# A change to a kernel

A Trainium2 kernel in raw Bass. Each change is traced through the code before it is run; then its result is given, and at the end why.

## The inputs

From the reference program:

~~~python
D_MODEL = 1024
BATCH = 1
SEQ = 256
DEPTH = 2
GRID_W = 64
CTX_LEN = 256
HEAD_DIM = 64
N_SLOTS = D_MODEL // HEAD_DIM
CONV_CH = D_MODEL // 2
CONV_W = 3
NA_HEADS = N_SLOTS // 2
NA_ROWS = 8
NA_COLS = 16
SWA_HEADS = N_SLOTS // 2
SWA_KV_HEADS = max(1, SWA_HEADS // 4)
SWA_WINDOW = 128
BLOCK = 128
DIFF_HEADS = N_SLOTS // 4
D_FF = 256 * math.ceil(8 * D_MODEL / 3 / 256)
N_EXPERTS = 8
TOP_K = 2
D_FF_EXPERT = D_FF // 2
ROPE_THETA = 10000.0
EPS = 1e-6
NEG = -1e30
N_EVEN = (DEPTH + 1) // 2
N_ODD = DEPTH // 2
NA_W = NA_HEADS * HEAD_DIM
EV_Q = 3 * CONV_CH + NA_W
EV_KV = 2 * NA_W
EV_OUT = CONV_CH + NA_W
C_Q = SWA_HEADS * HEAD_DIM
C_KV = SWA_KV_HEADS * HEAD_DIM
D_QK = DIFF_HEADS * 2 * HEAD_DIM
D_V = DIFF_HEADS * 2 * HEAD_DIM
OD_Q = C_Q + D_QK
OD_KV = 2 * C_KV + D_QK + D_V
OD_OUT = C_Q + D_V
NORM_EPS = 1e-6
D_FF_2 = 2816
CONV_CH_2 = 1024
CONV_WIDTH = 31
SSM_D_INNER = 1024
SSM_HEAD_DIM = 64
SSM_HEADS = SSM_D_INNER // SSM_HEAD_DIM
SSM_GROUPS = 2
def setup_inputs(seed=0):
    out = dict(first_inputs(seed))
    for name, value in second_inputs(seed + 1).items():
        if name != "x":
            out[name + "_2"] = value
    return out
def setup_inputs(seed=0):
    import zlib
    import numpy as np
    out = dict(_drawn_inputs(seed))
    spreads = {}
    factors = {'ev_q_g': 8.0,
     'ev_k_g': 8.0,
     'ev_rpb': 8.0,
     'od_cq_g': 8.0,
     'od_ck_g': 8.0,
     'od_sink': 8.0,
     'od_dq_g': 6.592,
     'od_dk_g': 3.808,
     'od_lam_q1': 2.892,
     'od_lam_k2': 4.086,
     'od_subln_g': 3.364,
     'conv_dw_b_2': 2.708,
     'conv_ln_b_2': 5.211,
     'ssm_conv_b_2': 3.173}
    for name, (base, spread) in spreads.items():
        noise = np.random.default_rng([zlib.crc32(name.encode()), seed]).standard_normal(out[name].shape)
        drawn = base * np.exp(spread * noise) if base else spread * noise
        out[name] = jnp.asarray(drawn.astype(out[name].dtype))
    for name, factor in factors.items():
        out[name] = (out[name] * factor).astype(out[name].dtype)
    return out
~~~

## The kernel

This version passes the check below. Parts that the changes do not touch are left out, as marked.

~~~python
from contextlib import ExitStack
import concourse.bass as bass
from concourse import mybir
import numpy as np
F32 = mybir.dt.float32
F32R = mybir.dt.float32r
ACT = mybir.ActivationFunctionType
ALU = mybir.AluOpType
AX = mybir.AxisListType
P = 128
TOK = 256
NT = TOK // P
D = 1024
KD = D // P
N = 512
HD = 64
# ... lines 17 to 21 left out
EXPERTS = 8
# ... lines 23 to 29 left out
        self.turn = None
# ... lines 31 to 35 left out
def twice(count, ahead):
    if count.turn is None:
        return 2 * count.n + ahead
    return count.turn * (2 * count.per) + (2 * count.n + ahead)
# ... lines 40 to 51 left out
        self.eng, self.sem, self.plan, self.key, self.n = eng, sem, plan, key, 0
    def put(self, ins, name=None):
        ins.then_inc(self.sem, 1)
        self.n += 1
        for each in name if isinstance(name, tuple) else (name,):
            if each:
                self.plan["new"][each] = (self.key, self.n)
        return ins
    def link(self, ins, name=None):
        self.put(ins, name)
        self.eng.wait_ge(self.sem, self.n)
# ... lines 63 to 66 left out
    after = (i[:, None] > i[None, :]) * 1.0
# ... lines 68 to 73 left out
    before = np.broadcast_to((e[None, :] < e[:, None]).reshape(1, -1) * 1.0, (P, EXPERTS * EXPERTS))
    iota = np.broadcast_to(np.arange(TOK + 1) * 1.0, (P, TOK + 1))
    base = np.concatenate([ident, upto, after, lat, ctx, before, pick, iota], 1)
# ... lines 77 to 97 left out
def program(nc, a, out, plan):
# ... lines 99 to 102 left out
    def sem(name):
        if name not in sems:
            sems[name] = ctx.enter_context(nc.semaphore(name))
        return sems[name]
# ... lines 107 to 114 left out
    xhi = sb("xhi", [P, KD, TOK], F32R)
    xlo = sb("xlo", [P, KD, TOK], F32R)
    tmp = sb("tmp", [P, NT, D])
# ... lines 118 to 122 left out
    ident, upto, after = kb[:, 0:P], kb[:, P:2 * P], kb[:, 2 * P:3 * P]
    pick_lat, pick_ctx = kb[:, 3 * P:4 * P], kb[:, 4 * P:5 * P]
    before = kb[:, 5 * P:5 * P + 64]
# ... lines 126 to 133 left out
    negm = sb("negm", [P, 64])
    den = sb("den", [P, 64])
    mhalf = sb("mhalf", [P, 96])
    few = sb("few", [P, 16])
    seed, epsc, onec, sublng, lame = few[:, 0:2], few[:, 2:3], few[:, 3:4], few[:, 4:5], few[:, 5:9]
# ... lines 139 to 161 left out
    R_E = region("e", p=([P, 2, NT, 6 * N], F32), qT=([P, 4, 2 * TOK], F32), kT=([P, 4, 2 * TOK], F32),
# ... lines 163 to 175 left out
    R_M = region("m", hhi=([P, FT, TOK], F32R), hlo=([P, FT, TOK], F32R), xmhi=([P, NT, D], F32R),
# ... lines 177 to 181 left out
    QKV = 4608
    R_A = region("a", p=([P, NT, QKV], F32), qT=([P, 12, TOK], F32), kT=([P, 12, TOK], F32),
                 dist=([P, NT, TOK], F32R), dil=([P, 3, NT, TOK], F32R), slope=([P, 8, P], F32R),
                 one=([P, P], F32R))
    psum = [ctx.enter_context(nc.psum_tensor(f"bank{i}", [P, N], F32)) for i in range(8)]
# ... lines 187 to 226 left out
        def after(self, name):
            if not plan["dry"]:
                key, n = old[name]
                self.eng.wait_ge(sem(f"{key}_done"), n)
# ... lines 231 to 233 left out
    class Split:
# ... lines 235 to 243 left out
        def half(self, j):
            if self.r.turn is None and self.r.n >= self.total:
                return
            slot, s = self.r.n % RAWS, (2 * self.r.n + j) % 4
            rows, n = 2, N
            if self.r.turn is None and self.r.n in self.shapes:
                rows, n = self.shapes[self.r.n][j], self.shapes[self.r.n][2]
            part, whole = raw[slot][:, 2 * j:2 * j + rows, 0:n], whi[s][:, 0:rows, 0:n]
            if self.high:
                halved = self.r.turn is None and self.r.n == self.halved
                if halved and j == 0:
                    self.eng.wait_ge(sem("first_half"), 16)
                if j == int(halved):
                    v = 16 * (self.r.n // RAWS + 1)
                    if self.r.turn is not None:
                        v = self.r.turn * (16 * self.r.per // RAWS) + v
                    self.eng.wait_ge(sem(f"raw_in{slot}"), v)
                if 2 * self.r.n + j >= 4:
                    self.eng.wait_ge(sem("w_used"), twice(self.r, j - 3))
                nc.scalar.activation(whole, part, ACT.Copy).then_inc(sem("w_hi"), 1)
            else:
                self.eng.wait_ge(sem("w_hi"), twice(self.r, j + 1))
                nc.vector.tensor_tensor(wlo[s][:, 0:rows, 0:n], part, whole.bitcast(F32), ALU.subtract)\
                    .then_inc(sem("w_lo"), 1)
        def step(self, between=None, urgent=False):
            ahead = self.until is None or self.r.n < self.until
            if ahead and not urgent:
                self.half(0)
            self.used.n += 1
            if between:
                self.eng.wait_ge(sem("w_used"), twice(self.used, 0))
                between()
            if ahead and urgent:
                self.half(0)
            if ahead:
                self.half(1)
                self.r.n += 1
            if self.beside:
                self.beside(self.steps)
                self.steps += 1
# ... lines 284 to 289 stand in the diff
                self.r.n += 1
        def first(self):
            self.until = None
# ... lines 293 to 296 left out
    class Use:
# ... lines 298 to 301 left out
        def between_tiles(self, work):
            self.amid = work
        def tile_by_tile(self, xh, xl, k0, kt, n, banks, start, stop, mark=None):
            cut = 1 if kt == 2 else 2
            for t, bank in enumerate(banks):
# ... lines 307 to 310 left out
                for j, (b0, b1) in enumerate(((0, cut), (cut, kt))):
                    s = (2 * self.r.n + j) % 4
                    if t == 0:
                        self.eng.wait_ge(sem("w_lo"), twice(self.r, j + 1))
# ... lines 315 to 320 left out
                    if t == len(banks) - 1:
                        ins.then_inc(sem("w_used"), 1)
# ... lines 323 to 325 left out
        def unit(self, xh, xl, k0, kt, n, banks, start, stop):
# ... lines 327 to 329 left out
            for j, (b0, b1) in enumerate(((0, cut), (cut, kt))):
                s = (2 * self.r.n + j) % 4
                self.eng.wait_ge(sem("w_lo"), twice(self.r, j + 1))
# ... lines 333 to 351 left out
                ins.then_inc(sem("w_used"), 1)
# ... lines 353 to 368 left out
                            ins.then_inc(sem("w_used"), 1)
# ... lines 370 to 438 left out
        def pair(self, n, former, also=None, later=None):
# ... lines 440 to 487 left out
        def pair(self, n, former, tile, roots=None):
# ... lines 489 to 501 left out
        def down(self, f, post=None):
# ... lines 503 to 542 left out
        def down(self, f, post=None):
# ... lines 544 to 568 left out
    row_root = lambda t: ss[:, 92 + t:93 + t]
    def dense(side, post=None, roots=None):
# ... lines 571 to 593 left out
        def after(self, *names):
            for name in names:
                if plan["dry"]:
                    continue
                key, n = old[name]
                self.eng.wait_ge(sem(f"{key}_done"), n)
    def blocks(cols_, order):
        return [b if isinstance(b, tuple) else (b, min(N, cols_ - b)) for b in (order or range(0, cols_, N))]
# ... lines 602 to 604 left out
    def project_load(ld, w, k, cols_, first=0, extra=None, order=None):
# ... lines 606 to 609 left out
    def project_pe(e, s, xs, cols_, tag, extra=None, order=None, by_tile=False):
        for i, (c, n) in enumerate(blocks(cols_, order)):
            if e.outs.n >= 3:
                e.eng.wait_ge(sem("out_done"), e.outs.n - 2)
            total = sum(k for _, _, k in xs)
            done = 0
            for xh, xl, k in xs:
                for k0 in range(0, k, 4):
                    banks = (G, U, O)[e.outs.n % 3]
                    if by_tile and c + N >= cols_ and done + 4 == total:
                        s.tile_by_tile(xh, xl, k0, 4, n, banks, done == 0, True, "tile_out")
                    else:
                        s.unit(xh, xl, k0, 4, n, banks, done == 0, done + 4 == total)
                    done += 4
            e.outs.n += 1
            if extra:
                extra(i)
    def project_act(e, s, k, cols_, to, extra=None, post=None, order=None, scale=None, roots=None, held=False):
        narrow_units(s, k, cols_, order)
        for i, (c, n) in enumerate(blocks(cols_, order)):
            banks = (G, U, O)[e.outs.n % 3]
            def take():
                if post:
                    post(c // N, banks)
                    e.eng.sem_inc(sem("out_done"), 1)
                    return
                if roots and i == 0:
                    roots()
                for t in range(NT):
                    ins = nc.scalar.activation(to(t, c, n), banks[t][:, 0:n], ACT.Copy,
                                               scale=scale(t) if scale else 1.0)
                ins.then_inc(sem("out_done"), 1)
            for u in range(k // P // 4):
                if post and c + N >= cols_ and u == k // P // 4 - 1:
# ... lines 644 to 661 stand in the diff
            if extra:
                extra(i)
    def tiled(dep, t):
        return dep + str(t) if dep.endswith(":h") else dep
    def rms_act(e, src, tag, *deps):
# ... lines 667 to 695 left out
        banks = norm_banks(e, norm_kind(tag))
# ... lines 697 to 716 left out
    def norm_dve(e, src, tag, to=None, between=None):
# ... lines 718 to 731 left out
        banks = norm_banks(e, norm_kind(tag))
# ... lines 733 to 748 left out
        banks = turn_banks(e, tag, posted)
# ... lines 750 to 756 left out
        for t, half in ahead:
# ... lines 758 to 765 left out
        s.needs[(0, 0)] = lambda: e.after(f"{tag}:x00")
        s.needs[(1, 0)] = second_tile
        s.needs[(0, 4)] = second_half
        s.needs[(1, 4)] = lambda: e.after(f"{tag}:x11")
    def raw_act(e, s, tag, of, gain_, posted):
        banks = turn_banks(e, tag, posted)
# ... lines 772 to 793 left out
        banks = turn_banks(e, tag, posted)
# ... lines 795 to 854 left out
        for n, (row, to) in enumerate(vec_sums(p)):
# ... lines 856 to 890 left out
        f.down(FF, also=lambda c, n: inside_ffn_pe(e, f, (FF1, IN_O0)[st], c, n))
# ... lines 892 to 922 left out
        e.eng.wait_ge(sem("out_done"), outs + c + 1)
# ... lines 924 to 933 left out
        e.eng.wait_ge(sem("out_done"), outs + c + 1)
# ... lines 935 to 943 left out
    def resid_dve(e, hh, tag, outs=None, banks=GATES):
        e.after(tag + ":gate")
        if outs is not None:
            e.eng.wait_ge(sem("out_done"), outs)
# ... lines 948 to 999 left out
    LATE = {(0, 0): ({0: [6], 1: [7], 2: [8], 3: [9]}, 4), (0, 1): ({0: [4], 1: [5], 2: [10], 3: [11]}, None)}
    late_rows = tmp[:, :, :].rearrange("p t d -> p (t d)")
    def late(l, st, chunk_, turn_=None):
        chunks, turn_at = LATE[l, st]
        def extra(i):
            for c in chunks.get(i, ()):
                chunk_(c)
            if turn_ and i == turn_at:
                turn_()
        return extra
# ... lines 1010 to 1020 left out
            e.eng.wait_ge(sem("out_done"), e.outs.n - 2)
# ... lines 1022 to 1040 left out
                e.eng.wait_ge(sem("out_done"), 2)
# ... lines 1042 to 1047 left out
        e.eng.wait_ge(sem("out_done"), 4)
# ... lines 1049 to 1052 left out
            e.eng.wait_ge(sem("out_done"), e.outs.n - 1)
# ... lines 1054 to 1056 left out
    def mod_chunk_act(e, s, c):
        bank = (G, U, O)[e.outs.n % 3][0]
        part, c0 = c // 2, c * N % D
        to = {0: mr[0:4, c0:c0 + N], 1: mr[0:4, D + c0:D + c0 + N], 2: gates[0:4, 0, c0:c0 + N],
              3: late_rows[0:4, c0:c0 + N], 4: late_rows[0:4, D + c0:D + c0 + N],
              5: gates[0:4, 1, c0:c0 + N]}[part]
        def take():
            nc.scalar.activation(to, bank[0:4, :], ACT.Copy).then_inc(sem("out_done"), 1)
        s.step()
        s.step(take)
        e.outs.n += 1
# ... lines 1068 to 1075 left out
    def first_norm_act(e, half):
        banks = norm_banks(e, "first")
        scale, shift = modulated(0, 0, 0)
# ... lines 1079 to 1087 left out
    def mod_columns_dve(e, i, gain, cols_, name, bank=None):
# ... lines 1089 to 1091 left out
        for st in range(2):
            e.link(nc.vector.scalar_tensor_tensor(out=scal[:, i, :, st], in0=mod[:, 2 * i + 1, :, st],
                                                  scalar=1.0, in1=gain, op0=ALU.add, op1=ALU.mult), name)
    def mod_dve(e, s):
        for n, c in enumerate(EARLY):
# ... lines 1097 to 1101 left out
                early_columns_dve(e, 0)
            elif n == 2:
# ... lines 1104 to 1109 stand in the diff
        got = EARLY_COLS[half][:, 0:32].rearrange("p (a k s) -> p a k s", a=2, s=2)
        for i in range(2):
            e.link(nc.vector.tensor_copy(mod[:, i, ks, :], got[:, i, ks, :]))
        for st in range(2):
# ... lines 1114 to 1121 left out
    class Early:
# ... lines 1123 to 1142 left out
        def cut_dve(self, e, s, r):
            e.after(f"{self.tag}:xe{r}")
            e.eng.wait_ge(sem("w_used"), twice(s.used, 0))
# ... lines 1146 to 1158 left out
    def scores_of(it, i):
        bank, n, adds = SC[i % 2], it["n"], it["adds"]
        ins = nc.tensor.matmul(bank[:, 0:n], it["q"], it["k"], start=True, stop=not adds)
        for j, (l_, r_) in enumerate(adds):
            ins = nc.tensor.matmul(bank[:, 0:r_.shape[-1]], l_, r_, start=False, stop=j == len(adds) - 1)
        return ins
# ... lines 1165 to 1169 left out
    def turned_over(it, u, row):
# ... lines 1171 to 1177 stand in the diff
        def scores(i):
            if ready:
                ready(e, i)
            if i >= 2:
                e.eng.wait_ge(sem("exp_done"), base + i - 1)
# ... lines 1183 to 1194 stand in the diff
                e.eng.wait_ge(sem("probT_done"), tb + i - 1)
            if turn:
                turn(e, i)
            turned_over(items[i], i, prob[i % 2]).then_inc(sem("prob_turned"), 1)
            if i >= 1:
                outputs(i - 1)
            if aside:
                aside(e, i)
        outputs(last - 1)
    def attn_dve(e, base, items, every=None, tb=None):
        tb = base if tb is None else tb
        def take(i):
            e.eng.wait_ge(sem("prob_turned"), tb + i + 1)
            if i >= 2:
                e.eng.wait_ge(sem("out_ready"), tb + i - 1)
            n = items[i]["n"]
            nc.vector.tensor_copy(probT[i % 2][:, 0:n], PT[i % 2][:, 0:n]).then_inc(sem("probT_done"), 1)
        for i, it in enumerate(items):
            e.eng.wait_ge(sem("scores"), base + i + 1)
            nc.vector.tensor_reduce(negm[:, i:i + 1], SC[i % 2][:, 0:it["n"]], AX.X, ALU.max, negate=True)\
                .then_inc(sem("max_done"), 1)
            if i >= 1:
                take(i - 1)
# ... lines 1218 to 1226 stand in the diff
            if i >= 2:
                e.eng.wait_ge(sem("prob_turned"), tb + i - 1)
            nc.scalar.activation(prob[i % 2][:, 0:it["n"]], SC[i % 2][:, 0:it["n"]], ACT.Exp,
                                 bias=negm[:, i:i + 1], accum_out=den[:, i:i + 1]).then_inc(sem("exp_done"), 1)
    def odd_first_pe(e, items):
# ... lines 1232 to 1234 left out
        for i in range(2):
            e.after(f"ckT{i}")
            scores_of(items[i], i).then_inc(sem("scores"), 1)
    def odd_attn_pe(e, s, base, items):
        last, place = len(items), odd_places(items)
        def scores(i):
            if i == FIRST_PAIR:
                e.after("dlT", "dkT")
            e.eng.wait_ge(sem("exp_done"), base + i - 1)
            scores_of(items[i], i).then_inc(sem("scores"), 1)
        def outputs(i):
# ... lines 1246 to 1248 left out
            product_of(items[i], place[i]).then_inc(sem("out_ready"), 1)
# ... lines 1250 to 1259 left out
        for i in range(last):
            if i + 2 < last:
                scores(i + 2)
            if i == 0:
                e.eng.wait_ge(sem("out_done"), e.outs.n)
            if i == last - 1:
                break
            if i in place:
                turn_over(i)
                if waiting is not None:
# ... lines 1270 to 1280 left out
            e.eng.wait_ge(sem("scores"), base + i + 1)
# ... lines 1282 to 1295 left out
                e.eng.wait_ge(sem("out_ready"), base + u - 1)
# ... lines 1297 to 1314 left out
    def paired(ap, half):
        return ap.rearrange("p (j s d) -> p j s d", s=2, d=HD)[:, :, half, :]
    def over(col_ap, heads, width):
        return col_ap.rearrange("p (h o) -> p h o", o=1).broadcast_to([P, heads, width])
    p_e, qT, kT, cT = R_E["p"], R_E["qT"], R_E["kT"], R_E["cT"]
# ... lines 1320 to 1326 left out
        items = []
# ... lines 1328 to 1342 left out
    EV_ORDER = [c * N for c in (3, 4, 0, 1, 2, 5)]
# ... lines 1344 to 1350 left out
    def even_pool(e):
# ... lines 1352 to 1356 left out
        for hd in range(NA_H):
            if hd >= 2:
                e.eng.wait_ge(sem("scores"), 2 * (hd - 1))
# ... lines 1360 to 1397 left out
    def even_ctx_dve(e, i, outs):
        if i < NT:
            if i == 0:
                e.eng.wait_ge(sem("out_done"), outs)
            gated_dve(e, 0, i)
        if i == 2:
# ... lines 1404 to 1411 stand in the diff
                e.after("convT0")
            for b in range(2 * (i - 17), 2 * (i - 17) + 2):
                conv_tile_dve(e, 0, b)
    def odd_zeros_dve(e, st):
        e.after(f"qT_ps{st}")
        e.link(nc.vector.memset(p_e[0:HD, st, :, 1536:2048], 0.0), f"odd zeros{st}")
    def even_lat_act(e, i, outs):
# ... lines 1419 to 1424 left out
        if i in (6, 7):
            if i == 6:
                e.eng.wait_ge(sem("out_done"), outs + 3)
            even_squares_act(e, 0, i - 6)
    def even_ctx_act(e, i, outs):
        if i == 4:
            even_q_out(e, 0, T)
        if i == 6:
            e.eng.wait_ge(sem("out_done"), outs + 3)
# ... lines 1434 to 1438 left out
        if i in (12, 16):
# ... lines 1440 to 1447 stand in the diff
                c = (b % 2) * TOK + t * P
                ins = nc.tensor.transpose(banks[b // 2][:, c:c + P], src(t)[:, at + b * P:at + b * P + P], ident)
        return ins
    def even_ctx_pe(e, i):
        rows_ = lambda st: lambda t: p_e[:, st, t, :]
# ... lines 1453 to 1464 left out
        if i == 4:
            e.after("convT0", "qk_e:1")
            e.put(turn_pairs(T, rows_(1), 2048), "kT_ps1")
            e.eng.wait_ge(sem("out_done"), e.outs.n - 1)
# ... lines 1469 to 1496 left out
    def conv_tile_dve(e, st, b, to=None, gate=None):
        to = xf if to is None else to
# ... lines 1499 to 1517 left out
        e.eng.wait_ge(sem("out_ready"), base + n_items)
# ... lines 1519 to 1526 left out
    def heads_out_pe(e, tag, rows_=lambda t: tmp[:, t, :]):
        e.after(tag + ":o")
        for b in range(4):
            for t in range(NT):
                c = (b % 2) * TOK + t * P
                ins = nc.tensor.transpose(psum[6 + b // 2][:, c:c + P], rows_(t)[:, b * P:b * P + P], ident)
        e.put(ins, tag + ":oT_ps")
# ... lines 1534 to 1554 left out
        s.needs[2] = between
# ... lines 1556 to 1571 left out
            ins.then_inc(sem("out_done"), 2)
# ... lines 1573 to 1581 left out
            e.eng.wait_ge(sem("out_done"), e.outs.n)
# ... lines 1583 to 1598 left out
        items = []
# ... lines 1600 to 1611 left out
        items = []
# ... lines 1613 to 1637 left out
        e.link(nc.vector.scalar_tensor_tensor(out=c, in0=c, scalar=lame[:, 0:1], in1=den[:, n - 1:n],
                                              op0=ALU.mult, op1=ALU.mult))
        own, other = rows4[(i - 1) % 4], rows4[i % 4]
        e.put(nc.vector.scalar_tensor_tensor(out=other, in0=other, scalar=c, in1=own,
                                             op0=ALU.mult, op1=ALU.add), f"merged{i}")
# ... lines 1643 to 1727 left out
            e.eng.wait_ge(sem("out_done"), outs + 2)
# ... lines 1729 to 1738 left out
            e.eng.wait_ge(sem("out_done"), outs + 2)
# ... lines 1740 to 1751 left out
            e.eng.wait_ge(sem("out_done"), outs)
# ... lines 1753 to 1763 left out
            e.eng.wait_ge(sem("out_done"), outs + 2)
# ... lines 1765 to 1828 left out
        e.eng.wait_ge(sem("out_done"), e.outs.n)
# ... lines 1830 to 1884 left out
        e.eng.wait_ge(sem("out_ready"), base + odd_places(items)[W_LAST[half]] + 1)
# ... lines 1886 to 1903 left out
            e.eng.wait_ge(sem("w_used"), twice(s.used, 0))
            odd_values_act(e, e.outs.n - 1, 1).then_inc(sem("out_done"), 1)
# ... lines 1906 to 1944 left out
        e.eng.wait_ge(sem("out_ready"), base + odd_places(items)[(D_HALF, len(items) - 1)[half]] + 1)
# ... lines 1946 to 1983 left out
    mhi, mlo, xmhi, xmlo, ohi, olo, sel, selT, mask, kept, turn, order, slot_of, weight, share, ids = R_M.values()
# ... lines 1985 to 1996 left out
        s.until = s.used.n + ahead
# ... lines 1998 to 2072 left out
        e.link(nc.vector.scalar_tensor_tensor(out=kept[:, 0, :], in0=O[0][:, 64:72], scalar=float(EXPERTS),
                                              in1=kept[:, 1, :], op0=ALU.mult, op1=ALU.add))
# ... lines 2075 to 2131 left out
        banks = G
# ... lines 2133 to 2143 left out
        for banks, rows in ((G, xmhi), (T, xmlo)):
# ... lines 2145 to 2154 left out
        for banks, x_ in ((G, xhi), (T, xlo)):
# ... lines 2156 to 2362 left out
        def post(c, banks, done=None):
# ... lines 2364 to 2378 left out
        def post(c, banks, done=None):
# ... lines 2380 to 2398 left out
        e.link(nc.vector.scalar_tensor_tensor(out=h[:, t, part], in0=y[:, t, part], scalar=ss[:, t:t + 1],
                                              in1=h[:, t, part], op0=ALU.mult, op1=ALU.add),
               (f"{tag}:h{t}{half}", tag + ":h"))
# ... lines 2402 to 2430 left out
    HY_ORDER = [c * N for c in (2, 3, 0, 1, 6, 7, 8, 4, 5)]
# ... lines 2432 to 2864 left out
    def dil_cut_dve(e, t):
        part = lambda ap: ap[:, 0:4, t * P:t * P + P]
        e.after(f"att_a:oT{t}")
        e.link(nc.vector.tensor_copy(part(xhi), part(xf)))
        e.put(nc.vector.tensor_tensor(part(xlo), part(xf), part(xhi).bitcast(F32), ALU.subtract), f"cat_a:x{t}")
    def dil_aside_pe(e, i):
        if i == A_TURN:
            dil_turn_pe(e, 0, PT[(i - 1) % 2])
# ... lines 2873 to 2879 stand in the diff
            dil_turn_act(e, 0, PT[(A_TURN - 1) % 2])
    def dil_out_pe(e, s):
        def ready(t):
            if t:
                dil_turn_pe(e, 1, psum[6])
            e.after(f"cat_a:x{t}")
        s.tiles_apart(xhi, xlo, N, [(G, U, O)[(e.outs.n + c) % 3] for c in range(2)], ready)
        e.outs.n += 2
    p_a, qTa, kTa, dist, dil, slope, one = (R_A[n] for n in ("p", "qT", "kT", "dist", "dil", "slope", "one"))
# ... lines 2889 to 2906 left out
    def raw_out(gi):
        return (y if gi < 4 else hc)[:, (gi % 4) // 2, (gi % 2) * N:(gi % 2) * N + N]
# ... lines 2909 to 2918 left out
    def dil_act(e, i):
# ... lines 2920 to 2925 left out
        if i == 5:
            for hd in range(8):
                e.put(nc.scalar.activation(slope[:, hd, :], ident, ACT.Copy, scale=2.0 ** -(hd + 1)), "masks")
        if i % 2 == 0 and 4 <= i < 4 + 2 * 6:
            r = i // 2 - 2
# ... lines 2931 to 2936 stand in the diff
                    e.put(nc.scalar.activation(flat3(kTa[:, at:at + 2, :]), T[b][:, :], ACT.Copy), f"dilqk{r}")
                    continue
                e.put(nc.scalar.activation(flat3(qTa[0:HD, at:at + 2, :]), T[b][0:HD, :], ACT.Copy, scale=HD ** -0.5))
                e.put(nc.scalar.activation(odd_rows[r][HD:P, 2 * b * TOK:2 * b * TOK + 2 * TOK], T[b][HD:P, :], ACT.Copy,
                                           scale=HD ** -0.5), f"dilqk{r}")
    def dil_pe(e, i):
        if 1 <= i <= 6:
            r = i - 1
            e.eng.wait_ge(sem("out_done"), e.outs.n - 1)
            if r:
                e.after(f"dilqk{r - 1}")
            for b in range(4):
                for t in range(NT):
# ... lines 2950 to 2957 stand in the diff
                if i == at:
                    part(e, base, 0)
            if i in (31, 32, 34):
                merge_scale_dve(e, 0, (31, 32, 34).index(i))
            if i in (35, 36):
                merge_add_dve(e, 0, i - 34, raw_out(0))
            if i == A_TURN + 4:
                dil_cut_dve(e, 0)
        def raw_take(gi):
            e.eng.wait_ge(sem("out_ready"), TURNED4 + 8 * gi + 8)
            for half in range(2):
                e.link(nc.vector.tensor_copy(paired(raw_out(gi), half),
                                             paired(psum[4 + 2 * (gi % 2) + half][:, :], half)), f"raw{gi}")
        return every, raw_take
    grp = lambda ap, t, g: ap[:, (t * 3 + g) * 8:(t * 3 + g) * 8 + 8]
# ... lines 2973 to 2990 left out
    def merge_scale_dve(e, t, g):
        part = raw_out(t * 3 + g)
        e.link(nc.vector.tensor_tensor(heads(part), heads(part), over(grp(negm, t, g), 8, HD), ALU.mult))
    def merge_add_dve(e, t, g, to):
        former = raw_out(t * 3) if g == 1 else to
        e.link(nc.vector.tensor_tensor(to, former, raw_out(t * 3 + g), ALU.add), f"att_a:o{t}")
# ... lines 2997 to 3006 stand in the diff
               f"weight exps{t}")
    p_ctx = [p_e[:, 1, t, 0:2 * D] for t in range(NT)]
    halves_of = lambda ap: lambda t: ap[:, t * D:t * D + D]
    dead = p_e[:, 0, :, :].rearrange("p t c -> p (t c)")
# ... lines 3011 to 3015 left out
    def context_conv_pe(e, s):
# ... lines 3017 to 3024 left out
        def extra(i):
# ... lines 3026 to 3044 left out
    def ff0_pe(e, s):
# ... lines 3046 to 3051 left out
        def extra(i):
# ... lines 3053 to 3085 left out
    def inside_ffn_pe(e, f, x, c, n):
        if c == 0 and n in (2, 4):
            if n == 2:
# ... lines 3089 to 3094 stand in the diff
    TURNED4 = 56
    STAGES = plan["stop"]
    def on(n):
        return STAGES >= n
    with ctx:
        block = ctx.enter_context(nc.Block())
        @block.sync
        def _(sp):
            ld = Load(sp)
            mod_load(ld, 0, EARLY)
            for st in range(2):
                project_load(ld, a["ev_w_in"][0], D, 6 * N, extra=late(0, st, lambda c: mod_load(ld, 0, (c,))),
                             order=EV_ORDER)
# ... lines 3108 to 3189 left out
        def _(act):
# ... lines 3191 to 3194 left out
            for name in ("silu_done", "turned_hi"):
                act.sem_inc(sem(name), 1)
            s.first()
# ... lines 3198 to 3220 stand in the diff
                    dense_mod_act(e, f, st)
                s.with_(None)
            if on(3):
                act.sem_inc(sem("out_done"), 2)
# ... lines 3225 to 3241 left out
            if on(5):
                roots = lambda tag: lambda: e.after(f"{tag}:root0", f"{tag}:root1")
# ... lines 3244 to 3248 left out
                project_act(e, s, D, HYB - SSM_H, lambda t, c, n: p_h[:, t, c:c + n], scale=row_root,
                            roots=roots("in_h"), order=HY_ORDER)
# ... lines 3251 to 3255 left out
            if on(6):
                for tag, l, g_, of, posted in (("a1", 0, 4, "rh", "proj"), ("b0", 1, 0, "ra1", "ffn")):
                    raw_act(e, s, tag, of, lambda k: gain_b2(l, g_)[:, k:k + 1], posted)
# ... lines 3259 to 3267 stand in the diff
                raw_act(e, s, "b1", "rat", lambda k: gain_b2(1, 4)[:, k:k + 1], "proj")
                dense(f, post_act(e, s, "rb1"), roots("b1"))
        @block.vector
        def _(dve):
# ... lines 3272 to 3275 left out
            for name in ("product_ready", "turned_lo", "y_done"):
                dve.sem_inc(sem(name), 1)
            s.first()
            mod_dve(e, s)
            for st in range(2):
                if st == 0:
# ... lines 3282 to 3300 stand in the diff
                    if i in (8, 10):
# ... lines 3302 to 3304 left out
                            context_gated_dve(e, (i - 8) // 2)
# ... lines 3306 to 3311 stand in the diff
                project_dve(e, s, D, D)
                s.with_(None)
# ... lines 3314 to 3319 stand in the diff
                    dense_mod_dve(e, f, st)
# ... lines 3321 to 3338 left out
            if on(5):
                roots = lambda tag: lambda: e.after(f"{tag}:root0", f"{tag}:root1")
# ... lines 3341 to 3351 left out
            if on(6):
                for i, (tag, l, g_, of, posted) in enumerate((("a1", 0, 4, "rh", "proj"), ("b0", 1, 0, "ra1", "ffn"))):
# ... lines 3354 to 3363 stand in the diff
                project_dve(e, s, D // 2, D, post=lambda c, banks, done=None: rat(c, banks, done) if done
                            else e.link(rat(c, banks)))
                raw_dve(e, s, "b1", "rat", lambda k: gain_b2(1, 4)[:, k:k + 1], "proj")
                dense(f, post_dve(e, "rb1", 5), roots("b1"))
                resid2_dve(e, "rb1", 1, 1)
        @block.tensor
        def _(pe):
            e = Engine(pe, "pe")
            s = Use(pe)
            f = FfnPe(pe, s)
# ... lines 3374 to 3379 stand in the diff
                    s.needs[2] = lambda: last_early_pe(e)
                chunks = late_pe(e, s, 0, st)
                def also(i):
                    if st == 0 and i == 4:
                        e.after("in_e1:xe1")
# ... lines 3385 to 3405 stand in the diff
                    follow(e, s, f"ff{st}")
                    dense_mod_pe(e, f, st)
                    resid_pe(e, f"res_f{st}", (pick_lat, pick_ctx)[st], 1)
            if on(3):
                e.outs.n += 2
                e.after("in_o0:xe1")
                for st, n in enumerate((OW, OW - OQ)):
                    follow(e, s, f"in_o{st}")
                    def also(i):
                        if st:
                            odd_q_pe(e, i)
                            if i == 1:
                                s.needs[6] = lambda: s.between_tiles(lambda: odd_first_pe(e, O_ITEMS))
                        elif i == 0:
                            pe.wait_ge(sem("y_done"), f.ys.n)
                        elif i in (2, 3):
                            IN_O1.turn_pe(e, i - 2)
# ... lines 3423 to 3438 left out
            if on(6):
                for tag, of, posted in (("a1", "rh", "proj"), ("b0", "ra1", "ffn")):
# ... lines 3441 to 3452 stand in the diff
def kernel(**inputs):
# ... lines 3454 to 3477 left out
~~~

## The check

Each version is built for the chip and then run in the instruction-level simulator with its race detector on. The run must end, and the outputs must be finite and agree with the reference within bounds. A version can fail by a data race, a semaphore race, a deadlock, NaN or inf, wrong values, a read of memory that it has not written, or a refusal by the build. The simulator fills memory that was never written with NaN and refuses most reads of bytes that still belong to an earlier tile. The race detector takes semaphore waits and drains, with what follows from them, as order. Queue order serves between TensorE's matmuls and transposes, except in the row-tile case below; on another engine it does not order a compute instruction's write after an earlier compute instruction's read, whatever the distance. It also counts as data races, when nothing orders them, two engines on one PSUM bank and 32-partition quadrant, reads included; two matmuls from different row tiles of one tiling mode into one bank and quadrant; and two Pool instructions in which different Q7 cores both read or both write the same 16 partitions, the cores being counted from each operand's start partition. A wait on an engine's compute instruction covers its earlier compute instructions. Most reads of SBUF or PSUM bytes last written under another tensor's name are refused, padding included.

## Change 1, to the kernel above

~~~diff
--- before.py
+++ after.py
@@ -284,6 +284,9 @@
         def last(self, work):
             self.used.n += 1
             work(lambda: self.eng.wait_ge(sem("w_used"), twice(self.used, 0)))
+        def open_step(self):
+            self.half(0)
+            self.used.n += 1
         def late(self, j):
             self.half(j)
             if j == 1:
@@ -644,18 +647,25 @@
                     s.last(lambda done: post(1, banks, done))
                     e.eng.sem_inc(sem("out_done"), 1)
                     continue
-                mine = u == k // P // 4 - 1 and not (held and i == len(blocks(cols_, order)) - 1)
-                s.step(take if mine else None)
+                final = held and u == k // P // 4 - 1 and i == len(blocks(cols_, order)) - 1
+                if final and s.until is None:
+                    s.open_step()
+                    continue
+                s.step(take if u == k // P // 4 - 1 and not final else None)
             e.outs.n += 1
             if extra:
                 extra(i)
-    def project_dve(e, s, k, cols_, extra=None, post=None, order=None):
+        return lambda t: nc.scalar.activation(to(t, c, n), banks[t][:, 0:n], ACT.Copy, scale=scale(t) if scale else 1.0)
+    def project_dve(e, s, k, cols_, extra=None, post=None, order=None, opened=False):
         narrow_units(s, k, cols_, order)
         for i, (c, n) in enumerate(blocks(cols_, order)):
             banks = (G, U, O)[e.outs.n % 3]
             for u in range(k // P // 4):
                 if post and c + N >= cols_ and u == k // P // 4 - 1:
                     s.last(lambda done: post(1, banks, done))
+                    continue
+                if opened and u == k // P // 4 - 1 and i == len(blocks(cols_, order)) - 1:
+                    s.open_step()
                     continue
                 s.step((lambda: post(c // N, banks)) if post and u == k // P // 4 - 1 else None)
             e.outs.n += 1
@@ -1104,6 +1114,8 @@
                 cut_x(e, "in_e0", range(2), lambda b: f"in_e0:xf{2 * b + 1}")
         early_columns_dve(e, 1)
         cut_x(e, "in_e0", range(2, 4), lambda b: f"in_e0:xf{2 * b + 1}")
+    def exp_table_act(e):
+        e.put(nc.scalar.activation(few[:, 15:16], onec, ACT.Exp))
     def early_columns_dve(e, half):
         e.after(f"mod0:cols{half}")
         ks = slice(4 * half, 4 * half + 4)
@@ -1171,7 +1183,13 @@
         for k in range(it["n"] // P):
             ins = nc.tensor.transpose(PT[u % 2][:, k * P:k * P + P], row[:, k * P:k * P + P], ident)
         return ins
-    def attn_pe(e, base, items, ready, *deps, turn=None, aside=None, tb=None):
+    def attn_first_pe(e, items, ready, *deps):
+        e.after(*deps)
+        for i in range(2):
+            if ready:
+                ready(e, i)
+            scores_of(items[i], i).then_inc(sem("scores"), 1)
+    def attn_pe(e, base, items, ready, *deps, turn=None, aside=None, tb=None, begun=False):
         e.after(*deps)
         last = len(items)
         tb = base if tb is None else tb
@@ -1183,12 +1201,15 @@
             scores_of(items[i], i).then_inc(sem("scores"), 1)
         def outputs(i):
             e.eng.wait_ge(sem("probT_done"), tb + i + 1)
+            if begun and i == 0:
+                e.eng.wait_ge(sem("out_done"), e.outs.n)
             if items[i].get("o_free"):
                 items[i]["o_free"](e)
             product_of(items[i], i).then_inc(sem("out_ready"), 1)
-        scores(0)
+        if not begun:
+            scores(0)
         for i in range(last):
-            if i + 1 < last:
+            if i + 1 < last and not (begun and i == 0):
                 scores(i + 1)
             e.eng.wait_ge(sem("exp_done"), base + i + 1)
             if i >= 2:
@@ -1218,9 +1239,15 @@
             if every:
                 every(i)
         take(len(items) - 1)
-    def attn_act(e, base, items, also=None, tb=None):
+    def attn_act(e, base, items, also=None, tb=None, values=None, used=None):
         tb = base if tb is None else tb
         for i, it in enumerate(items):
+            if values and i == 0:
+                e.eng.wait_ge(sem("scores"), base + 1)
+                e.put(values(0))
+            if values and i == 2:
+                e.eng.wait_ge(sem("w_used"), twice(used, 0))
+                values(1).then_inc(sem("out_done"), 1)
             if also:
                 also(i)
             e.eng.wait_ge(sem("max_done"), base + i + 1)
@@ -1404,8 +1431,8 @@
             e.put(nc.vector.memset(cT[:, :, 0:1], 0.0))
             e.link(nc.vector.memset(cT[:, :, TOK + 1:TOK + 2], 0.0), "pads")
             e.link(nc.vector.memset(qT[HD:P, :, :], 0.0), "even zeros")
-        if i == 5:
-            odd_zeros_dve(e, 0)
+        if i in (5, 16):
+            odd_zeros_dve(e, i // 16)
         even_heads_dve(e, 1, i)
         if i in (17, 18):
             if i == 17:
@@ -1440,8 +1467,8 @@
             (conv_u_act, conv_g_act)[i // 16](e, 0, T)
         if i == 18:
             even_k_out(e, 1)
-        if i == 19:
             even_q_out(e, 1, (G, U, O)[(outs + 10) % 3])
+            exp_table_act(e)
     def turn_pairs(banks, src, at):
         for b in range(4):
             for t in range(NT):
@@ -2873,7 +2900,10 @@
     def dil_before_turn_pe(e, i):
         if i == A_TURN + 1:
             e.after("att_a:oT0")
-    def dil_also_act(e, i):
+    DIL_HI, DIL_LO = 4, 5
+    def dil_also_act(e, s, i):
+        if i == DIL_HI:
+            s.late(1)
         if i == 30:
             merge_act(e, 0)
         if i == A_TURN + 2:
@@ -2931,6 +2961,8 @@
             e.after(f"dilT{r}")
             if r == 0:
                 e.after("qa zeros")
+            if r == 5:
+                exp_table_act(e)
             for b in range(2):
                 at = 4 * (r % 3) + 2 * b
                 if r >= 3:
@@ -2950,8 +2982,10 @@
                     c, at = (b % 2) * TOK + t * P, r * N + b * P
                     ins = nc.tensor.transpose(T[b // 2][:, c:c + P], p_a[:, t, at:at + P], ident)
             e.put(ins, f"dilT{r}")
-    def dil_every(e, base):
+    def dil_every(e, s, base):
         def every(i):
+            if i == DIL_LO:
+                s.late(1)
             if i >= 9 and (i - 9) % 8 == 0:
                 raw_take((i - 9) // 8)
             for at, part in ((27, merge_low_dve), (30, merge_share_dve)):
@@ -2997,10 +3031,15 @@
     def merge_dve(e, base):
         merge_low_dve(e, base, 1)
         merge_share_dve(e, base, 1)
-        for g in range(3):
+        for g in range(2):
             merge_scale_dve(e, 1, g)
-            if g:
-                merge_add_dve(e, 1, g, tmp[:, 1, 0:N])
+        merge_add_dve(e, 1, 1, tmp[:, 1, 0:N])
+        e.eng.wait_ge(sem("out_ready"), TURNED4 + len(A_ITEMS))
+        share = grp(negm, 1, 2).rearrange("p (j s) -> p j s", s=2)
+        for half in range(2):
+            e.link(nc.vector.tensor_tensor(paired(raw_out(5), half), paired(psum[6 + half][:, :], half),
+                                           share[:, :, half:half + 1].broadcast_to([P, 4, HD]), ALU.mult))
+        merge_add_dve(e, 1, 2, tmp[:, 1, 0:N])
     def merge_act(e, t):
         e.after(f"merge low{t}")
         e.link(nc.scalar.activation(negm[:, 24 * t:24 * t + 24], negm[:, 24 * t:24 * t + 24], ACT.Exp),
@@ -3089,6 +3128,7 @@
                 e.eng.wait_ge(sem("silu_done"), f.pairs.at(0))
             x.turn_pe(e, n // 4)
     E_ITEMS = [even_items(0), free_gates(even_items(1))]
+    EV_STEPS = 2 * (len(EV_ORDER) + sum(len(c) for c in LATE[0, 1][0].values()))
     LATE_HI, LATE_LO = (1, 2, 3, 5), (5, 7, 9, 11)
     O_ITEMS, A_ITEMS = odd_items(), dilated_items()
     ATT0 = [0, 16, 32, 48, 64]
@@ -3198,23 +3238,30 @@
             mod_act(e, s)
             for st in range(2):
                 s.with_(lambda i, outs=e.outs.n: (even_lat_act, even_ctx_act)[st](e, i, outs))
-                project_act(e, s, D, 6 * N, lambda t, c, n: p_e[:, st, t, c:c + n],
-                            late(0, st, lambda c: mod_chunk_act(e, s, c)), order=EV_ORDER)
+                s.until = s.used.n + EV_STEPS if st else None
+                values = project_act(e, s, D, 6 * N, lambda t, c, n, st=st: p_e[:, st, t, c:c + n],
+                                     late(0, st, lambda c: mod_chunk_act(e, s, c)), order=EV_ORDER, held=st == 1)
             s.with_(None)
             for st in range(2):
                 def squares(i):
-                    if st and i in LATE_HI:
+                    if i in LATE_HI:
                         s.late(LATE_HI.index(i) % 2)
                     if st and i in (4, 6):
                         e.after("res_e0:h")
                         FF0.squares_act(e, (i - 4) // 2)
-                attn_act(e, ATT0[st], E_ITEMS[st], squares)
+                attn_act(e, ATT0[st], E_ITEMS[st], squares, values=None if st else values, used=s.used)
                 s.until = None
                 heads_out_act(e, f"att_e{st}")
+                if st:
+                    act.sem_inc(sem("out_done"), 1)
+                    e.outs.n += 1
                 s.with_(lambda i, outs=e.outs.n: (context_conv_act, ff0_act)[st](e, i, outs))
                 s.until = None if st else s.r.n + 2
                 project_act(e, s, D, D, lambda t, c, n: y[:, t, c:c + n])
                 s.with_(None)
+                if st:
+                    act.sem_inc(sem("out_done"), 2)
+                    e.outs.n += 2
             if on(2):
                 for st in range(2):
                     s.with_(lambda i: inside_ffn_act(e, (FF1, IN_O0)[st], ("res_e1:h", "res_f0:h")[st], i))
@@ -3259,9 +3306,10 @@
                     dense(f, post_act(e, s, "r" + tag), roots(tag))
                 raw_act(e, s, "in_at", "rb0", lambda k: gain_b2(1, 2)[:, k:k + 1], "ffn")
                 s.with_(lambda i: dil_act(e, i))
-                project_act(e, s, D, QKV, lambda t, c, n: p_a[:, t, c:c + n], scale=row_root, roots=roots("in_at"))
+                values = project_act(e, s, D, QKV, lambda t, c, n: p_a[:, t, c:c + n], scale=row_root,
+                                     roots=roots("in_at"), held=True)
                 s.with_(None)
-                attn_act(e, ATT0[4], A_ITEMS, lambda i: dil_also_act(e, i), tb=TURNED4)
+                attn_act(e, ATT0[4], A_ITEMS, lambda i: dil_also_act(e, s, i), tb=TURNED4, values=values, used=s.used)
                 merge_act(e, 1)
                 dil_turn_act(e, 1, psum[6])
                 project_act(e, s, D // 2, D, None, post=post_act(e, s, "rat"))
@@ -3282,19 +3330,18 @@
                     s.with_(lambda i: even_lat_dve(e, s, i))
                 else:
                     s.with_(lambda i, outs=e.outs.n: even_ctx_dve(e, i, outs))
+                s.until = s.used.n + EV_STEPS if st else None
                 project_dve(e, s, D, 6 * N, late(0, st, lambda c: mod_chunk_dve(e, s)), order=EV_ORDER)
                 if st == 0:
                     mod_columns_dve(e, 1, gain2(0), "late0:cols", "late0")
-            e.eng.wait_ge(sem("out_done"), e.outs.n)
             s.with_(None)
-            odd_zeros_dve(e, 1)
             for st, src in enumerate((h, hc)):
                 def every(i):
                     if st and i == 0:
                         resid_scale_dve(e, "res_e0", first_out, 1)
                     if st and i in (1, 2):
                         resid_add_dve(e, h, "res_e0", i - 1)
-                    if st and i in LATE_LO:
+                    if i in LATE_LO:
                         s.late(LATE_LO.index(i) % 2)
                     if i in (4, 6):
                         cut_pair(e, f"cat_e{st}", (i - 4) // 2, conv1_out if st else None)
@@ -3306,6 +3353,7 @@
                 attn_dve(e, ATT0[st], E_ITEMS[st], every=every)
                 heads_out_dve(e, f"att_e{st}", 16, ATT0[st], lambda half: slice(half, 7 + half, 2))
                 cut_x(e, f"cat_e{st}", range(2, 4), lambda b: f"att_e{st}:oT{b}")
+                e.outs.n += st
                 first_out = e.outs.n
                 s.until = None if st else s.r.n + 2
                 s.with_(lambda i: ff0_dve(e, s, i, first_out) if st else context_conv_dve(e, i, first_out))
@@ -3314,6 +3362,7 @@
                 if st:
                     resid_half_dve(e, src, f"res_e{st}", first_out, 0)
                     resid_half_dve(e, src, f"res_e{st}", first_out, 1)
+                    e.outs.n += 2
             if on(2):
                 for st, src in enumerate((h, hc)):
                     s.with_(lambda i: inside_ffn_dve(e, s, (FF1, IN_O0)[st], i))
@@ -3354,10 +3403,9 @@
                     raw_dve(e, s, tag, of, lambda k: gain_b2(l, g_)[:, k:k + 1], posted)
                     dense(f, post_dve(e, "r" + tag, 2 + i), roots(tag))
                 raw_dve(e, s, "in_at", "rb0", lambda k: gain_b2(1, 2)[:, k:k + 1], "ffn")
-                project_dve(e, s, D, QKV)
-                every, raw_take = dil_every(e, ATT0[4])
+                project_dve(e, s, D, QKV, opened=True)
+                every, raw_take = dil_every(e, s, ATT0[4])
                 attn_dve(e, ATT0[4], A_ITEMS, every=every, tb=TURNED4)
-                raw_take(5)
                 merge_dve(e, ATT0[4])
                 dil_cut_dve(e, 1)
                 rat = post_dve(e, "rat", 4)
@@ -3374,6 +3422,9 @@
             pe.sem_inc(sem("turned"), 1)
             setup_pe(e)
             mod_pe(e, s)
+            def even_ready(e, i):
+                if i % NT == 0:
+                    e.after(f"bias{i // NT}")
             for st in range(2):
                 follow(e, s, f"in_e{st}")
                 if st == 0:
@@ -3385,21 +3436,25 @@
                     chunks(i)
                     if st:
                         even_ctx_pe(e, i)
+                        if i == 4:
+                            s.needs[6] = lambda: s.between_tiles(lambda: attn_first_pe(
+                                e, E_ITEMS[0], even_ready, "qT0", "kT0", "kT1", "qT1", "odd zeros0"))
                     elif i in (1, 2):
                         IN_E1.turn_pe(e, i - 1)
                 project_pe(e, s, [(xhi, xlo, KD)], 6 * N, f"in_e{st}", also, EV_ORDER)
-            e.eng.wait_ge(sem("out_done"), e.outs.n)
             for st in range(2):
-                def ready(e, i):
-                    if st == 0 and i % NT == 0:
-                        e.after(f"bias{i // NT}")
-                e.eng.wait_ge(sem("out_done"), e.outs.n)
-                attn_pe(e, ATT0[st], E_ITEMS[st], ready, f"qT{st}", "kT0", "kT1", "qT1", f"convT{st}", f"convU{st}",
-                        f"odd zeros{st}")
-                heads_out_pe(e, f"att_e{st}")
+                e.eng.wait_ge(sem("out_done"), e.outs.n - (0 if st else 1))
+                attn_pe(e, ATT0[st], E_ITEMS[st], None if st else even_ready, f"qT{st}", "kT0", "kT1", "qT1",
+                        f"convT{st}", f"convU{st}", f"odd zeros{st}", begun=st == 0)
                 follow(e, s, f"cat_e{st}")
+                def heads_out():
+                    e.after(f"cat_e{st}:x1")
+                    heads_out_pe(e, f"att_e{st}")
+                s.needs[2] = heads_out
+                e.outs.n += st
                 extra = (context_conv_pe, ff0_pe)[st](e, s)
                 project_pe(e, s, [(xhi, xlo, KD)], D, f"out_e{st}", extra)
+                e.outs.n += 2 * st
             if on(2):
                 e.eng.wait_ge(sem("out_done"), e.outs.n)
                 for st in range(2):
@@ -3441,12 +3496,17 @@
                     raw_pe(e, s, tag, of, posted)
                     dense(f)
                 raw_pe(e, s, "in_at", "rb0", "ffn")
-                project_pe(e, s, [(xhi, xlo, KD)], QKV, "in_at", lambda i: dil_pe(e, i))
-                e.eng.wait_ge(sem("out_done"), e.outs.n)
+                def also(i):
+                    dil_pe(e, i)
+                    if i == QKV // N - 2:
+                        s.needs[6] = lambda: s.between_tiles(lambda: attn_first_pe(
+                            e, A_ITEMS, None, "dilqk2", "dilqk5", "masks", "qa last zeros"))
+                project_pe(e, s, [(xhi, xlo, KD)], QKV, "in_at", also)
+                e.eng.wait_ge(sem("out_done"), e.outs.n - 1)
                 attn_pe(e, ATT0[4], A_ITEMS, lambda e, i: e.after(f"raw{i // 8 - 2}") if i % 8 == 0 and i >= 16
                         else None, "dilqk2", "dilqk5", "masks", "qa last zeros",
                         turn=lambda e, i: dil_before_turn_pe(e, i), aside=lambda e, i: dil_aside_pe(e, i),
-                        tb=TURNED4)
+                        tb=TURNED4, begun=True)
                 dil_out_pe(e, s)
                 raw_pe(e, s, "b1", "rat", "proj")
                 dense(f)
~~~

### Trace

1. Hunks in order:
 - `Split.open_step`: `half(0)`, then `used.n += 1`; touches `w_hi`, `w_lo`.
 - `project_act` and `project_dve`: the last unit is held or opened, and a closure over the last `banks, c, n` is returned.
 - `exp_table_act` writes `few[:,15:16]`.
 - `attn_first_pe`, and `begun` in `attn_pe`: the first two scores move, and `out_done` is waited in `outputs(0)`.
 - `attn_act`: `values(0)` at item 0, `values(1)` with `out_done` +1 at item 2.
 - `even_ctx_dve`: `odd_zeros_dve(1)` at step 16. `even_ctx_act`: q out at step 18.
 - Dilated part: `late(1)` at items 4 and 5, exp table at r=5, and `merge_dve` reads `psum[6:8]` directly.
 - `EV_STEPS`, `until`, and late halves for st=0 too.
 - Padding of `out_done` and `outs.n` by 1 and 2 at st=1; `heads_out` moved to `needs[2]`.
 - PE: `between_tiles` hooks for the even and dilated attentions.

2. Unit counts, even. `half` waits for `twice(r, j-3)`, so two units fit in the four `w` slots and r runs at used+2. `EV_ORDER` has 6 blocks, and `LATE[0,1]` has 4 chunks of two steps, so `EV_STEPS` = 2*(6+4) = 20. With used=u and r=u+2, steps 0 to 17 advance r to u+20. Steps 18 and 19 are not ahead, so r=used=u+20. Is `open_step` also run, which would convert half 0 twice? The test is `final and s.until is None`, and `until` is set, so `step(None)` runs. Items 1,2,3,5 on ACT give halves 0,1,0,1, and items 5,7,9,11 on DVE give the same. Both end at u+22 = used+2, which the following `until = s.r.n + 2` also expects.

3. Unit counts, dilated. `until` is None there. Seventeen steps keep r=used+2. `open_step` converts half 0 and raises used, so r=used+1, and `late(1)` at item 4 (ACT) or 5 (DVE) restores used+2. The ACT `half(0)` waits for `w_used` = first half of the last unit. That increment comes in the last tile of that half, before `attn_first_pe`. The names waited there include `dilqk5`, put by ACT at step 14 before this wait. No cycle appears. The producer of "qa last zeros" is in left-out lines.

4. Even hook. `also(4)` sets `needs[6]` after block 4, and `chunks(4)` is empty, so block 5 is the next and last. For QKV, 4608/512 = 9 blocks, and `QKV // N - 2` = 7 precedes block 8. The hook waits for `qT1`. Could ACT be holding that back? It is written at beside-step 18, after `step(None)` of block 5's first unit, before any wait on the last unit. At the former step 19 it would have been behind that unit; step 18 closes it.

5. `odd_zeros_dve(1)` at DVE step 16 waits for `qT_ps1`. The printed neighbour `turn_pairs(..., "kT_ps1")` stands at PE i=4, after steps 16 and 17. DVE has then converted unit 18, so units 16 and 17 are available. PE's `out_done >= 22` needs ACT's output 21, taken at step 15. The conv tiles at DVE 17 and 18 are not among the printed waits of that turn. The place in `even_heads_dve` that puts `qk_e:1` is left out.

6. Held values. Tile 0's matmuls precede score 0, so `wait_ge(scores, base+1)` covers bank 0. `values(1)` waits for `twice(used,0)`, the end of the last unit. It supplies the missing single `out_done`, and being later on ACT it covers `values(0)` too. PE item 1 reaches `outputs(0)`, waiting for full `out_done`. ACT's item 2 reaches `values(1)` without needing exp 2. Of ACT's exps PE's `scores(2)` needs only exp 0. The loop is open. With `begun`, i=0 skips `scores(1)` and i=1 issues `scores(2)`, so no item is doubled.

7. Banks. Before turning probabilities PE waits for `outs.n-1`, so every earlier output is out. Only the held output's pair remains, and it must be neither SC nor PT. Taking four early chunks, outputs before st=1 are 4+10=14 and the last is 23, 23%3=2, so `O`. The q turn at `(outs+10)%3` = 0 uses `G`, cleared by `qT1`. For the dilated case the starting count is in left-out lines. The new padding totals 1+2=3, which leaves later residues unchanged.

8. DVE lost `wait_ge(out_done, outs.n)`. Its first write to xhi is `cut_pair` at i=4, after `scores >= base+5`. That matmul follows both tiles of the projection on TensorE, so the old readers are finished. V columns are read by products only, behind full `out_done`.

9. `heads_out` at `needs[2]`. It first waits for `cat_e{st}:x1`, replacing what that key may have held, then for `att_e:o`, and writes banks 6 and 7. Block 0 of st=0 is output 24, `G`, and at st=1 the +1 turns 26 (`O`, perhaps still read by DVE as attention output) into 27 (`G`). ACT and DVE await the turned heads before their projection, but two weight units are already converted, so PE can reach the turn.

10. Padding. `act.sem_inc(sem("out_done"), 1)` follows PE's wait for 26, so no earlier increment is outstanding. The +2 stands after the st=1 projection, whose last `take` ends in `then_inc(out_done, 1)`. Counts are 27+1=28, 29, then 31. Can a DVE wait for 29 be met by 28+2=30? The Trainium skill's PSUM page says a sequencer-only increment can fire while an engine instruction is in flight. After that take come `half(1)` and `ff0_act(3)`; whether the latter links on ACT's own semaphore is left out, as is the exact count in `resid_half_dve`. The printed `post(...)` followed by `sem_inc` leans on the same primitive, but whether `post` links is left out. This stays open, as a possible semaphore race.

11. Merge. The wait `TURNED4 + len(A_ITEMS)` = +48 equals the removed `raw_take(5)`'s 8*5+8. Banks 4+2*(5%2) = 6 and 7 agree. `share[:,:,half:half+1]` is [P,4,1] over [P,4,64], and head 2j+s matches `paired`. One PSUM input is legal on VectorE. PE waits only for raw0 to raw3 (i=16..40), so nobody printed misses `raw5`. The link chain precedes the final add, and `dil_turn_pe` to `psum[6]` waits for that add's name `att_a:o1`.

12. `exp_table_act` writes column 15 of a 16-column tile from `onec`. The printed names stop at column 8, so nothing printed collides.

13. Weighing: the counts of units, scores, outputs and merges agree, and the new cross-engine waits form no cycle. The riskiest new ordering is the held value copy against the products, closed by `if begun and i == 0: e.eng.wait_ge(sem("out_done"), e.outs.n)`. The remaining doubt is the +2 increment straight after a counted copy, whose possible covering wait is unseen. The forecast leans to a pass, with a semaphore race as the likeliest failure.

Verdict before the run: it passes the check (chance of passing: 60 in 100).

### Result

The version passed the check. It also gave the right result on a Trainium2 chip.

## Why change 1 passed

A near version read memory that it had not written, or went out of bounds:

~~~text
RuntimeError: Attempt to read data for sbuf tensor e_p (id: 62) accessed memory that's uninitialized
~~~

From that version to this one:

~~~diff
--- before.py
+++ after.py
@@ -3240,5 +3240,5 @@
                 s.with_(lambda i, outs=e.outs.n: (even_lat_act, even_ctx_act)[st](e, i, outs))
                 s.until = s.used.n + EV_STEPS if st else None
-                values = project_act(e, s, D, 6 * N, lambda t, c, n: p_e[:, st, t, c:c + n],
+                values = project_act(e, s, D, 6 * N, lambda t, c, n, st=st: p_e[:, st, t, c:c + n],
                                      late(0, st, lambda c: mod_chunk_act(e, s, c)), order=EV_ORDER, held=st == 1)
             s.with_(None)
~~~

The risk is in the deferred copy. `project_act` now returns a function that calls `to(t, c, n)` later, from `attn_act`, at items 0 and 2. After `project_act` returns, its own `banks`, `c` and `n` stay at the last block (c = 5 * N = 2560).

The caller's `st` does not stay. The second `for st in range(2)` sets it back to 0 before `values` is called. Both loops sit in one ACT function, and a Python lambda looks up a free name when it is called.

The line that holds is `lambda t, c, n, st=st: p_e[:, st, t, c:c + n]`. Its default fixes st = 1 while the context projection is set up, so columns 2560 to 3071 of `p_e[:, 1, t]` are written.

The near version lacks only `st=st`. Its two late copies go to `p_e[:, 0, t, 2560:3072]`, so the same columns of `p_e[:, 1]` stay unwritten. The message names `e_p` as uninitialized, which fits. The reading instruction is not named; likely it is an attention product reading the context values. The late copies would also overwrite the st = 0 block.

The rule is Python's name lookup, seen in the code. The values in the right place are ordered by `values(1).then_inc(sem("out_done"), 1)` and PE's full `out_done` wait before the first product.

The trace in hindsight. The forecast was right. The end of step 4 is true only of the old code, where the last step carried `take` and its wait on `w_used`. In this version step 19 is `step(None)` with `until` reached, as step 2 found, so it waits for nothing, and a q copy there would not have been behind the last unit. Step 1 is loose in one point: only `project_act` returns the closure; `project_dve` returns nothing. Step 6 decided it for order: score 0 covers the bank of tile 0, `twice(used, 0)` covers tile 1, and PE waits for the full count. The trace never asked where the late copy writes, so the binding of `st`, the point the near version breaks, went unexamined.

Step 10's doubt about the +2 increment is settled for the simulator: no semaphore race was reported. On the chip one right result is known, which does not prove an order.

Steps 3, 5, 7, 10 and 12 rested partly on left-out lines: the producer of "qa last zeros", the place of `qT_ps1`, the starting output counts, `ff0_act` with `resid_half_dve`, and other columns of `few`.

To carry over. When a change returns a Python closure that emits instructions later, check every free name in it and in the lambdas it calls against its value at call time. A loop variable reused by a following loop needs binding in a closure that is called only after it has been set again, as `st=st` does here.
